# A change to a kernel

A Trainium2 kernel in raw Bass. Each change is traced through the code before it is run; then its result is given, and at the end why.

## The inputs

From the reference program:

~~~python
D_MODEL = 1024
BATCH = 1
SEQ = 512
DEPTH = 1
D_DN = 512
DN_HEADS = 4
DN_HEAD_DIM = 128
CONV_WIDTH = 4
CHUNK = 64
D_ATT = 512
ATT_HEADS = 8
ATT_HEAD_DIM = 64
DILATED_PATTERNS = ((128, 1), (512, 4), (2048, 16))
N_BUCKETS = 32
MAX_DISTANCE = 2048
D_MIX = D_DN + D_ATT
D_IN = 4 * D_DN + 2 * DN_HEADS + 4 * D_ATT
EPS = 1e-6
HEAD_DIM = 64
SWA_HEADS = 8
SWA_KV_HEADS = 2
SWA_GROUP = SWA_HEADS // SWA_KV_HEADS
WINDOW = 128
DIFF_HEADS = 4
DIFF_VDIM = 2 * HEAD_DIM
BLOCK = 128
D_FF = 2816
CONV_WIDTH_2 = 3
RMS_EPS = 1e-6
NEG_INF = -1e30
SWA_Q = SWA_HEADS * HEAD_DIM
SWA_KV = SWA_KV_HEADS * HEAD_DIM
DIFF_QK = DIFF_HEADS * 2 * HEAD_DIM
DIFF_V = DIFF_HEADS * DIFF_VDIM
IN_COLS = SWA_Q + 2 * SWA_KV + 2 * DIFF_QK + DIFF_V + 2 * D_MODEL
_drawn_inputs = setup_inputs
def setup_inputs(seed=0):
    out = dict(first_inputs(seed))
    for name, value in second_inputs(seed + 1).items():
        if name != "x":
            out[name + "_2"] = value
    return out
def setup_inputs(seed=0):
    import zlib
    import numpy as np
    out = dict(_drawn_inputs(seed))
    spreads = {}
    factors = {'q_norm_w': 8.0,
     'k_norm_w': 8.0,
     'norm1_g_2': 8.0,
     'swa_sinks_2': 159.012,
     'diff_lambda_2': 2.68,
     'diff_subln_g_2': 30.997,
     'norm2_g_2': 8.0,
     'conv_b_2': 24.741,
     'final_g_2': 22.953}
    for name, (base, spread) in spreads.items():
        noise = np.random.default_rng([zlib.crc32(name.encode()), seed]).standard_normal(out[name].shape)
        drawn = base * np.exp(spread * noise) if base else spread * noise
        out[name] = __import__('jax').numpy.asarray(drawn.astype(out[name].dtype))
    for name, factor in factors.items():
        out[name] = (out[name] * factor).astype(out[name].dtype)
    return out
~~~

## The kernel

This version passes the check below. Parts that the changes do not touch are left out, as marked.

~~~python
import math
from contextlib import ExitStack
import numpy as np
import concourse.bass as bass
from concourse import mybir
F32 = mybir.dt.float32
F32R = mybir.dt.float32r
ACT = mybir.ActivationFunctionType
ALU = mybir.AluOpType
P = 128
SEQ = 512
D = 1024
KT = D // P
TT = SEQ // P
D_DN, DN_H = 512, 4
ATT_H, HD = 8, 64
# ... lines 17 to 21 left out
BLK = 2048
# ... lines 23 to 31 left out
C_ID, C_ONE, C_INVD, C_INVH, C_BLK, C_TRIU, C_STRIU, C_NM0, C_NMT0, C_LVL = range(10)
# ... lines 33 to 71 left out
def build(nc, a, out, toep):
    with ExitStack() as ctx:
# ... lines 74 to 80 left out
        def sb(name, shape, dt=F32):
            return at(name, shape, dt)[0]
        top[0] = (nc.sbuf_base + 31) // 32 * 32
        raw = [sb(f"raw{s}", [P, BLK]) for s in range(2)]
        whi = [sb(f"whi{s}", [P, BLK], F32R) for s in range(2)]
        wlo = [sb(f"wlo{s}", [P, BLK], F32R) for s in range(2)]
        split_at = top[0]
        hh = sb("h_hi", [P, KT, SEQ], F32R)
        hl = sb("h_lo", [P, KT, SEQ], F32R)
# ... lines 90 to 96 left out
        def m(n):
            return mats[:, n, :]
# ... lines 99 to 103 left out
        qcol, kcol, nw1, dncol, subcol = sc[:, 24:25], sc[:, 25:26], sc[:, 26:34], sc[:, 34:35], sc[:, 35:36]
        g1c, g2c, gfc = sc[:, 36:44], sc[:, 44:52], sc[:, 52:60]
        csil = sc[:, 60:68]
        beta, gdec, gc, egc, tail, bege, glst = (sc[:, 80 + 16 * k:96 + 16 * k] for k in range(7))
# ... lines 108 to 113 left out
        def col(name, n=0):
            return colA[:, ROWS_A[name] + n:ROWS_A[name] + n + 1]
        top[0] = U
        qkv = sb("dn_qkv", [P, 12, SEQ])
        zs = sb("dn_z", [P, 4, SEQ])
        gate = sb("att_gate", [P, 4, SEQ])
        qk_att = sb("att_qk", [P, 8, SEQ])
# ... lines 121 to 126 left out
        cv = [sb(f"conv{s}", [P, SEQ]) for s in range(2)]
# ... lines 128 to 142 left out
        toe = [sb(f"toe{h}", [P, SEQ]) for h in range(ATT_H)]
# ... lines 144 to 149 left out
        ktail = sb("dn_ktail", [P, TT, DN_H, P])
        vb = sb("dn_vb", [P, TT, DN_H, P])
        attnT = sb("dn_attnT", [P, TT, DN_H, P])
        Dk = [sb(f"dn_D{s}", [P, DN_H, P]) for s in range(2)]
        state = sb("dn_state", [P, DN_H, P])
        ends.append(top[0])
        X = at("dn_X", [P, TT, DN_H, P], offset=split_at)[0]
        XT = at("dn_XT", [P, TT, DN_H, P], offset=split_at + 8192)[0]
# ... lines 158 to 167 stand in the diff
        top[0] = U
# ... lines 169 to 202 left out
        bank = [ctx.enter_context(nc.psum_tensor(f"bank{b}", [P, SEQ], F32)) for b in range(8)]
        def four(ap):
            return ap.rearrange("p (h i) -> p h i", h=4)
        def over(ap, n=P):
            return ap.rearrange("p (h o) -> p h o", o=1).to_broadcast([P, 4, n])
# ... lines 208 to 213 left out
        S = Signals()
        def before(tag, what):
            n = int(tag[1])
            if tag[0] == "n":
                return n if what == "rs" else KT * n - KT * (n > 0 and what == "aff")
            return (n - 1) * (4 if what in ("out", "hi", "lo") else 32)
        class Chain:
            def __init__(self, eng, name):
                self.eng, self.sem, self.n = eng, S[name], 0
            def __call__(self, ins):
                ins.then_inc(self.sem, 1)
# ... lines 225 to 232 left out
        w_up = a["w_up_2"][0].rearrange("(k p) c -> p k c", p=P)
# ... lines 234 to 250 stand in the diff
            return range(before // 8, after // 8)
        block = ctx.enter_context(nc.Block())
        @block.sync
        def _(sp):
            def weights(n, dsts, i=0):
                s, use = n % 2, n // 2 + i
                if n >= 2:
                    sp.wait_ge(S["hi_ready"], n - 1 + 2 * i)
                    sp.wait_ge(S["lo_ready"], n - 1 + 2 * i)
                for dst, src in dsts(raw[s]):
                    sp.dma_start(dst, src).then_inc(S[f"raw_full{s}"], 16)
            def cols(w, c, width=256):
                def dsts(r):
                    v = r[:, :].rearrange("p (k c) -> p k c", k=KT)
                    return [(v[:, 4 * h:4 * h + 4, 0:width], w[:, 4 * h:4 * h + 4, bass.ds(c, width)])
                            for h in range(2)]
                return dsts
            sp.dma_start(mats[:, C_ID, :], a["k_mats"][:, 0:P]).then_inc(S["x_in_ident"], 16)
# ... lines 269 to 275 stand in the diff
            for j in range(4):
                weights(N_S1 + j, cols(w_out, 256 * j))
# ... lines 278 to 313 left out
        def start_xt(pool, c):
# ... lines 315 to 317 left out
            pool.tensor_tensor(XT[:, c], XT[:, c], each(ident), ALU.add).then_inc(S["dn_xt0"], 1)
        @block.gpsimd
        def _(pool):
            pool.dma_start(relT[:, :], a["rel_bias"].rearrange("h b -> b h"), allow_slow_non_contiguous=True).then_inc(S["in_rel"], 16)
            pool.dma_start(onehot[:, :], a["k_onehot"]).then_inc(S["in_rel"], 16)
            pool.dma_start(logm[:, :], a["k_logm"].to_broadcast([ATT_H, SEQ + P])).then_inc(S["in_rel"], 16)
            pool.dma_start(rowsM[:, :], a["b_ada_2"].rearrange("o (j p) -> (o j) p", p=P)).then_inc(S["in_rowsM"], 16)
# ... lines 325 to 331 stand in the diff
                pool.dma_start(ada_w[p % 2][:, :], a["w_ada_2"][0, kt * P:(kt + 1) * P, c * D:(c + 1) * D])\
# ... lines 333 to 343 left out
            for n in range(S0_BLOCKS):
                lo(n + 1)
                if n == 3:
# ... lines 347 to 366 stand in the diff
                    pool.wait_ge(S["g_ready"], 1)
                    pool.wait_ge(S["in_masks"], 16)
                if c >= 2:
                    pool.wait_ge(S["dn_grow"], c - 1)
# ... lines 371 to 376 stand in the diff
            pool.wait_ge(S["att_out"], 4)
            pool.dma_start(abase[:, :], a["k_alibi"]).then_inc(S["in_alibi"], 16)
            for n in range(N_S1 + 2, N_S2 + 10):
                lo(n)
# ... lines 381 to 438 left out
        FILL = {dil_steps: (S0_BLOCKS, 25, 32), swa_steps: (N_S2 + 9, GATE_T, 32), diff_steps: (N_S2 + 9, GATE_T, 16)}
        def steps_before(steps, w):
            return steps(w - 1) if w or steps is diff_steps else 0
        def tiles_done(steps, w):
            _, T, units = FILL[steps]
# ... lines 444 to 451 left out
        def evac(eng, T, i=0):
            eng.wait_ge(S[f"evac{T % 4}"], T // 4 + 1 + i)
        @block.tensor
        def _(pe):
            def bank_free(T, i=0):
                if T >= 4:
                    pe.wait_ge(S[f"evac{T % 4}"], T // 4 + i)
            def three(ps, lo, wcol, h_hi, h_lo, start, stop):
# ... lines 460 to 462 left out
                return pe.matmul(ps, wl, h_hi, start=False, stop=stop)
            def gemm(n, T, us=(0, 1), acts=None, ks=KT, stride=256, first=0, ready=None, i=0):
                ah, al = acts or (hh, hl)
                pe.wait_ge(S["lo_ready"], n + 1 + 2 * i)
# ... lines 467 to 478 stand in the diff
                    bank_free(T + k, i)
                    for kt in range(ks):
                        mm = three(ring(T + k)[:, :], n % 2, kt * stride + u * P + first,
                                   ah[:, kt, :], al[:, kt, :], kt == 0, kt == ks - 1)
                    mm.then_inc(S["tile_ready"], 1)
            def norm_sum(tag, b, kt):
                pe.wait_ge(S["rms_sq"], before(tag, "sq") + kt + 1)
                pe.matmul(bank[b][:, :], m(C_INVD), (sq if tag == "n0" else nsq)[kt % 2][:, :],
                          start=kt == 0, stop=kt == KT - 1).then_inc(S["rms_sum"], 1)
# ... lines 488 to 525 left out
            for n in range(S0_BLOCKS):
                if n == 0:
# ... lines 528 to 534 stand in the diff
                        if k == 0:
                            pe.wait_ge(S["brow_ready"], 2)
                        if k >= 2:
# ... lines 538 to 545 stand in the diff
                    mm.then_inc(S["ba_tr"], 1)
# ... lines 547 to 558 left out
            pe.wait_ge(S["v_ready"], 4)
# ... lines 560 to 566 stand in the diff
                units = list(units)
# ... lines 568 to 570 left out
                def qk(g):
                    if g >= len(maps):
                        return
                    if g >= 2:
                        pe.wait_ge(S["att_s"], before(tag, "s") + g - 1)
# ... lines 576 to 578 left out
                def turn(w):
                    pe.wait_ge(S["att_p"], before(tag, "p") + w + 1)
                    if w >= 2:
                        pe.wait_ge(S["att_pT"], before(tag, "pT") + w - 1)
# ... lines 583 to 617 left out
            pe.wait_ge(S["in_masks"], 16)
# ... lines 619 to 625 stand in the diff
                    pe.wait_ge(S["dn_dtb"], c - 1)
                pe.matmul(bank[c % 2][:, :], m(C_ONE), P1[:, c % 2].rearrange("p h i -> p (h i)"), start=True, stop=True)\
# ... lines 628 to 633 stand in the diff
                if c >= 1:
                    pe.wait_ge(S["dn_at"], 2 * c)
                tok = slice(c * P, (c + 1) * P)
                for h in range(DN_H):
# ... lines 638 to 641 left out
                for b, f in ((4, 4), (7, 8)):
# ... lines 643 to 645 left out
                        pe.wait_ge(S["dn_x"], c)
# ... lines 647 to 652 stand in the diff
                    mm = pe.transpose(bank[7][:, h * P:(h + 1) * P], AT[:, c, h, :], ident)
# ... lines 654 to 678 left out
            for c in range(TT):
                pe.wait_ge(S["dn_upd"], 4 * (N_LVL - 1) + c + 1)
                if c >= 1:
                    pe.wait_ge(S["dn_u"], c)
                    pe.wait_ge(S["dn_w"], c)
                for h in range(DN_H):
                    pe.matmul(bank[6][:, h * P:(h + 1) * P], XT[:, c, h, :], vb[:, c, h, :], start=True, stop=True)
# ... lines 686 to 691 stand in the diff
                    pe.wait_ge(S["dn_s"], c)
# ... lines 693 to 702 stand in the diff
                    pe.wait_ge(S["dn_u"], 4)
                    pe.wait_ge(S["dn_w"], 4)
# ... lines 705 to 724 stand in the diff
            norm_sum("n1", 2, 6)
            norm_sum("n1", 2, 7)
            gemm(N_S2, T_S2, ready=(S["rms_lo"], before("n1", "lo") + 1))
# ... lines 728 to 806 left out
        def _(act):
            link = Chain(act, "act_chain")
# ... lines 809 to 830 left out
            act.dma_start(dtb, a["dt_bias"].to_broadcast([P, DN_H])).then_inc(S["in_small"], 16)
            act.dma_start(alog, a["a_log"].to_broadcast([P, DN_H])).then_inc(S["in_small"], 16)
# ... lines 833 to 837 left out
            def hi(n, i=0):
# ... lines 839 to 845 stand in the diff
                act.activation(buf[kt % 2][:, :], src, ACT.Square).then_inc(S["rms_sq"], 1)
            def rsqrt(ps, y, yy, done):
                act.preload_act_table_set("natural_log_exp_and_others")
                link(act.activation(yy, ps, ACT.Ln, bias=eps))
                link(act.activation(y, yy, ACT.Exp, scale=-0.5))
                act.activation(yy, y, ACT.Square).then_inc(S[done], 1)
            act.wait_ge(S["scal_done"], 1)
            for kt in range(KT):
                act.wait_ge(S["xT_ready"], kt + 1)
                squares("n0", kt, xT[:, kt, :], sq)
# ... lines 856 to 861 stand in the diff
            act.wait_ge(S["scal_done"], 2)
# ... lines 863 to 869 stand in the diff
                    act.dma_start(toep, brow[:, :].rearrange("h (o x) -> h o x", o=1).to_broadcast([ATT_H, P, SEQ + P]))\
                        .then_inc(S["toep_out"], 16)
                ts = tiles_of(n)
# ... lines 873 to 887 stand in the diff
                    act.activation(sq[k % 2][:, :], src, ACT.Square).then_inc(S["sq_done"], 1)
                if n >= 1:
                    for k in norm_of(n - 1):
                        act.wait_ge(S["sum_done"], k + 1)
# ... lines 892 to 898 stand in the diff
                    act.activation(sl, sl, ACT.Ln, bias=1.0)
# ... lines 900 to 902 left out
            def attention(tag, units, tail):
# ... lines 904 to 907 left out
                def exps(w):
                    if w >= len(units):
                        return
                    for g in range(M * w, M * w + M):
                        n = maps[g]["k"].shape[-1]
                        stat = st[g % 4]
                        act.wait_ge(S["att_s"], before(tag, "s") + g + 1)
# ... lines 915 to 935 left out
            attention("a1", units_a1(), lambda w: gate_tiles(dil_steps, w))
# ... lines 937 to 939 left out
            for c in range(TT):
# ... lines 941 to 945 left out
                for h in range(DN_H):
                    ins = act.activation(Dk[c % 2][:, h, :], bank[c % 2][:, h * P:(h + 1) * P], ACT.Relu,
# ... lines 948 to 952 left out
                for h in range(DN_H):
                    ps = bank[4][:, h * P:(h + 1) * P]
                    act.activation(kbe[:, c, h, :], ps, ACT.Copy, scale=bege[:, 4 * c + h:4 * c + h + 1])
                    ins = act.activation(ktail[:, c, h, :], ps, ACT.Copy, scale=tail[:, 4 * c + h:4 * c + h + 1])
                ins.then_inc(S["dn_kv"], 1)
                act.wait_ge(S["dn_ktr"], 2 * c + 2)
                for h in range(DN_H):
                    ins = act.activation(vb[:, c, h, :], bank[7][:, h * P:(h + 1) * P], ACT.Copy,
                                         scale=beta[:, 4 * c + h:4 * c + h + 1])
                ins.then_inc(S["dn_kv"], 1)
            for T in range(29, 33):
                evac(act, T)
            act.activation(zs[:, :, :], zs[:, :, :], ACT.Silu).then_inc(S["gate_silu"], 1)
            act.activation(gate[:, :, :], gate[:, :, :], ACT.Silu).then_inc(S["gate_silu"], 1)
            act.preload_act_table_set("natural_log_exp_and_others")
# ... lines 968 to 1010 stand in the diff
                        act.wait_ge(S["tile_ready"], T + 1)
                        for k in range(2):
                            r = slice(64 * k, 64 * k + 64)
                            ins = act.activation(q_a2[r, t, :], ring(T)[r, :], ACT.Copy,
                                                 scale=HD ** -0.5 / SWA_SLOPES[2 * t + k])
                        ins.then_inc(S[f"evac{T % 4}"], 1)
                    elif j in (3, 4):
                        act.wait_ge(S["tile_ready"], T + 1)
                        act.activation(q_a3[:, t - 6, :], ring(T)[:, :], ACT.Copy,
                                       scale=HD ** -0.5 / DIFF_SLOPES[t - 6]).then_inc(S[f"evac{T % 4}"], 1)
# ... lines 1021 to 1043 left out
            for k in range(KT):
                act.activation(hh[:, k, :], branch_out(k), ACT.Copy).then_inc(S["att_hi"], 1)
            for j in range(4):
# ... lines 1047 to 1051 left out
                for q in (2 * j, 2 * j + 1):
                    act.wait_ge(S["merged_ready"], q + 1)
                    act.activation(mh[:, q, :], mS[q % 2][:, :], ACT.Copy).then_inc(S["mg_hi"], 1)
            for j in range(4):
                hi(N_S4 + j + 1)
# ... lines 1057 to 1073 stand in the diff
            hi(N_S6 + 10)
            for kt in range(KT):
                act.wait_ge(S["x3_ready"], kt + 1)
                squares("n3", kt, xT[:, kt, :], nsq)
            act.wait_ge(S["rms_sum"], before("n3", "sum") + KT)
            rsqrt(bank[0][:, :], nry[0][:, :], nry[1][:, :], "rms_rs")
            for t in range(TT):
                act.wait_ge(S["y_tr"], 2 * t + 1)
                act.activation(y_tok[:, t, 0:512], bank[(2 * t + 1) % 8][:, :], ACT.Copy).then_inc(S["y_out0"], 1)
        @block.vector
        def _(dve):
            link = Chain(dve, "dve_chain")
            def rest(dst, src, high, done):
                return dve.tensor_tensor(dst, src, high.bitcast(F32), ALU.subtract).then_inc(S[done], 1)
            def newton(ps, y, yy, done=None):
                ins = dve.scalar_tensor_tensor(yy, ps, eps, yy, op0=ALU.add, op1=ALU.mult)
                if done:
                    ins.then_inc(S[done[0]], 1)
                    dve.wait_ge(S[done[0]], done[1])
                else:
                    link(ins)
                link(dve.scalar_tensor_tensor(yy, yy, -3.0, y, op0=ALU.add, op1=ALU.mult))
# ... lines 1096 to 1112 left out
            def norm_h(tag, g, z, buf):
                for kt in range(KT + 1):
                    if 2 <= kt < KT:
                        dve.wait_ge(S["rms_lo"], before(tag, "lo") + kt - 1)
                    if kt < KT:
                        dve.scalar_tensor_tensor(buf[kt % 2][:, :], xT[:, kt, :], g[:, kt:kt + 1], z,
                                                 op0=ALU.mult, op1=ALU.mult).then_inc(S["rms_hf"], 1)
                    if kt >= 1:
                        dve.wait_ge(S["rms_hi"], before(tag, "hi") + kt)
                        rest(hl[:, kt - 1, :], buf[(kt - 1) % 2][:, :], hh[:, kt - 1, :], "rms_lo")
# ... lines 1123 to 1129 left out
            for k in range(2):
                ins = dve.tensor_tensor_reduce(out=lamrow[:, 128 * k:128 * k + 64], in0=lamrow[:, 128 * k:128 * k + 64],
# ... lines 1132 to 1139 left out
            def ada():
# ... lines 1141 to 1145 left out
                if kt == 0:
                    if c >= 2:
                        dve.wait_ge(S["ada_fold"], c - 1)
                    ins = dve.tensor_scalar(acc, ada_w[p % 2][:, :], csil[:, 0:1], None, ALU.mult)
                else:
                    dve.wait_ge(S["ada_piece"], p)
                    ins = dve.scalar_tensor_tensor(acc, ada_w[p % 2][:, :], csil[:, kt:kt + 1], acc, op0=ALU.mult, op1=ALU.add)
                ins.then_inc(S["ada_piece"], 1)
# ... lines 1154 to 1172 stand in the diff
                        dve.wait_ge(S["tile_ready"], T + 1)
                        dst = qk_att[:, T - 13, :] if n < 11 else v_att[:, T - 21, :]
                        dve.tensor_copy(dst, ps[:, :]).then_inc(S[f"evac{T % 4}"], 1)
                for _ in range(ADA_STEP.get(n, 0)):
                    ada()
                if n >= 1:
                    for k in norm_of(n - 1):
                        dve.wait_ge(S["rs_done"], k + 1)
                        newton(bank[2 + k % 2][:, :], ry[k % 2][:, :], ryy[k % 2][:, :], ("nt_done", k + 1))
                        if k < 8:
                            t, g = qkv[:, k, :], -0.5 * P ** -0.5 if k < 4 else -0.5
                        else:
# ... lines 1185 to 1191 stand in the diff
                    link(dve.tensor_tensor(x4(sa), ba_tok[:, :, 4:8],
                                           dtb.rearrange("p (o h) -> p o h", o=1).to_broadcast([P, TT, DN_H]), ALU.add))
# ... lines 1194 to 1200 stand in the diff
                                             ea.rearrange("p (o h) -> p o h", o=1).to_broadcast([P, TT, DN_H]),
# ... lines 1202 to 1205 left out
            def attention(tag, units, bias_wait, tail):
# ... lines 1207 to 1210 left out
                def scores(w):
                    if w >= len(units):
                        return
                    if w >= 2:
                        dve.wait_ge(S["att_p"], before(tag, "p") + w - 1)
                    for g in range(M * w, M * w + M):
# ... lines 1217 to 1224 left out
                        if mp["sink"] is None:
                            ins = dve.tensor_scalar(stat[:, 1:2], stat[:, 0:1], -mp["slope"], None, ALU.mult)
                        else:
                            ins = dve.tensor_scalar(stat[:, 1:2], stat[:, 0:1], mp["sink"], -mp["slope"], ALU.max, ALU.mult)
                        ins.then_inc(S["att_s"], 1)
                def probs(w):
                    n = units[w]["n"] * P
                    p = p_[w % 2][:, 0:n]
                    for k in range(M):
# ... lines 1234 to 1240 left out
                        if k == 0:
                            if w >= 2:
                                dve.wait_ge(S["att_t"], before(tag, "t") + w - 1)
                            ins = dve.tensor_scalar(p, s, stat[:, 3:4], None, ALU.mult)
# ... lines 1245 to 1276 left out
            for g, row, scale in ((g1c, ROWS_A["norm1_g"], 8), (g2c, ROWS_A["norm2_g"], 32)):
                link(dve.scalar_tensor_tensor(g, modc[:, scale:scale + 8], 1.0, colA[:, row:row + 8], op0=ALU.add, op1=ALU.mult))
                ins = dve.tensor_scalar(g, g, -0.5, None, ALU.mult)
# ... lines 1280 to 1285 left out
            for c in range(TT):
                four_c = slice(4 * c, 4 * c + 4)
                tok = slice(c * P, (c + 1) * P)
# ... lines 1289 to 1307 left out
                dve.tensor_tensor(X[:, c], X[:, c], each(ident), ALU.add).then_inc(S["dn_x"], 1)
            def masked(l, c):
                dve.wait_ge(S["dn_p1"], 4 * l + c + 1)
                dve.tensor_tensor(P1[:, c], four(bank[c % 2][:, :]), each(m(C_LVL + l)), ALU.mult).then_inc(S["dn_p1s"], 1)
            def update(l, c):
# ... lines 1313 to 1315 left out
                dve.tensor_tensor(XT[:, c], XT[:, c], four(bank[4 + c % 2][:, :]), ALU.subtract).then_inc(S["dn_upd"], 1)
# ... lines 1317 to 1322 left out
            for c in range(TT):
                dve.wait_ge(S["dn_uw"], c + 1)
# ... lines 1325 to 1359 stand in the diff
                    dve.wait_ge(S["tile_ready"], T + 1)
                    dve.tensor_tensor(xT[:, kt, :], xT[:, kt, :], ring(T)[:, :], ALU.add).then_inc(S[f"evac{T % 4}"], 1)
            dve.wait_ge(S["rms_rs"], before("n1", "rs") + 1)
# ... lines 1363 to 1365 left out
            for j in range(9):
                for T in (T_S2 + 2 * j, T_S2 + 2 * j + 1):
                    t = T - T_S2
                    ps = ring(T)
                    if j in (2, 5, 6, 7, 8):
                        dve.wait_ge(S["tile_ready"], T + 1)
                    if t == 4:
                        for g in range(2):
                            for half in range(2):
                                ins = dve.tensor_copy(k_a2[64 * half:64 * half + 64, g, :], ps[64 * g:64 * g + 64, :])
                        ins.then_inc(S[f"evac{T % 4}"], 1)
# ... lines 1377 to 1474 left out
    toep = nc.dram_tensor("bias_rows", (ATT_H, P, SEQ + P), F32, kind="Internal").ap()
# ... lines 1476 to 1478 left out
~~~

## The check

Each version is built for the chip and then run in the instruction-level simulator with its race detector on. The run must end, and the outputs must be finite and agree with the reference within bounds. A version can fail by a data race, a semaphore race, a deadlock, NaN or inf, wrong values, a read of memory that it has not written, or a refusal by the build. The simulator fills memory that was never written with NaN and refuses most reads of bytes that still belong to an earlier tile. The race detector takes semaphore waits and drains, with what follows from them, as order. Queue order serves between TensorE's matmuls and transposes, except in the row-tile case below; on another engine it does not order a compute instruction's write after an earlier compute instruction's read, whatever the distance. It also counts as data races, when nothing orders them, two engines on one PSUM bank and 32-partition quadrant, reads included; two matmuls from different row tiles of one tiling mode into one bank and quadrant; and two Pool instructions in which different Q7 cores both read or both write the same 16 partitions, the cores being counted from each operand's start partition. A wait on an engine's compute instruction covers its earlier compute instructions. Most reads of SBUF or PSUM bytes last written under another tensor's name are refused, padding included.

## Change 1, to the kernel above

~~~diff
--- before.py
+++ after.py
@@ -158,10 +158,10 @@
         AT = at("dn_AT", [P, TT, DN_H, P], offset=split_at + 24576)[0]
         P1 = at("dn_P1", [P, TT, DN_H, P], offset=split_at + 16384)[0]
         top[0] = V
+        mixf = [sb(f"mixf{s}", [P, SEQ]) for s in range(2)]
         s_a1 = [sb(f"s_a1{s}", [P, SEQ]) for s in range(2)]
         p_a1 = [sb(f"p_a1{s}", [P, SEQ]) for s in range(2)]
         pT_a1 = [sb(f"pT_a1{s}", [P, SEQ]) for s in range(2)]
-        mixf = [sb(f"mixf{s}", [P, SEQ]) for s in range(2)]
         nsq = [sb(f"nsq{s}", [P, SEQ]) for s in range(2)]
         nry = [sb(f"nry{s}", [P, SEQ]) for s in range(2)]
         nhf = [sb(f"nhf{s}", [P, SEQ]) for s in range(2)]
@@ -234,17 +234,19 @@
         w_dn = a["w_down_2"][0].rearrange("(k p) c -> p k c", p=P)
         N_S1, N_S2, N_S3, N_S4, N_S5, N_S6 = 17, 21, 38, 42, 46, 68
         T_S1, T_S2, T_S3, T_S4, T_S5 = 33, 41, 75, 91, 99
-        ADA_STEP = {1: 1, 2: 1, 3: 1, 4: 1, 5: 1, 6: 2} | {n: 4 for n in range(7, 13)}
+        ADA_STEP = {n: 1 for n in range(1, 7)} | {n: 3 for n in range(7, 12)}
         ADA_S0 = sum(ADA_STEP.values())
-        OFFS = [256 * n for n in range(6)] + [2048] + [2056 + 256 * n for n in range(6)] + [1536, 1792] \
+        OFFS = [2048] + [256 * n for n in range(6)] + [2056 + 256 * n for n in range(6)] + [1536, 1792] \
             + [2056 + 256 * n for n in (6, 7)]
         S0_BLOCKS = 13
         def norm_of(n):
-            if n < 4:
-                return [2 * n, 2 * n + 1]
+            if 1 <= n < 5:
+                return [2 * n - 2, 2 * n - 1]
             return [8 + 2 * (n - 7), 9 + 2 * (n - 7)] if 7 <= n < 11 else []
+        def used(buf, n):
+            return buf[:, :] if n else buf[:, :].rearrange("p (k c) -> p k c", k=KT)[:, :, 0:P]
         def tiles_of(n):
-            return [2 * n, 2 * n + 1] if n < 6 else [12] if n == 6 else [13 + 2 * (n - 7), 14 + 2 * (n - 7)]
+            return [0] if n == 0 else [2 * n - 1, 2 * n] if n < 7 else [13 + 2 * (n - 7), 14 + 2 * (n - 7)]
         def fold_at(n):
             before = sum(v for k, v in ADA_STEP.items() if k < n - 1)
             after = sum(v for k, v in ADA_STEP.items() if k < n)
@@ -269,7 +271,7 @@
             for t in range(TT):
                 sp.dma_start(x_tok[:, t, :], a["x"][0, t * P:(t + 1) * P, :]).then_inc(S[f"x_in{t}"], 16)
             for n in range(17):
-                if n == 6:
+                if n == 0:
                     weights(n, cols(w_in, OFFS[n], P))
                 else:
                     weights(n, cols(w_in, OFFS[n]))
@@ -325,7 +327,7 @@
             def lo(n, i=0):
                 s = n % 2
                 pool.wait_ge(S["hi_ready"], n + 1 + 2 * i)
-                pool.tensor_tensor(wlo[s][:, :], raw[s][:, :], whi[s][:, :].bitcast(F32), ALU.subtract)\
+                pool.tensor_tensor(used(wlo[s], n), used(raw[s], n), used(whi[s], n).bitcast(F32), ALU.subtract)\
                     .then_inc(S["lo_ready"], 1)
             def ada_load(p):
                 c, kt = divmod(p, KT)
@@ -347,20 +349,20 @@
                     pool.wait_ge(S["toep_out"], 16)
                     pool.wait_ge(S["cols_ready"], 2)
                     pool.wait_ge(S["scal_done"], 2)
-                    for h in range(ATT_H):
-                        pool.dma_start(toe[h][:, :],
-                                       bass.AP(toep.tensor, h * P * (SEQ + P) + P - 1, [[SEQ + P - 1, P], [1, SEQ]]))\
-                            .then_inc(S[f"toe_in{h}"], 16)
-                for _ in range(ADA_STEP.get(n, 0)):
+                if 3 <= n < 3 + ATT_H:
+                    h = n - 3
+                    pool.dma_start(toe[h][:, :],
+                                   bass.AP(toep.tensor, h * P * (SEQ + P) + P - 1, [[SEQ + P - 1, P], [1, SEQ]]))\
+                        .then_inc(S[f"toe_in{h}"], 16)
+                for _ in range(ADA_STEP.get(n - 1, 0)):
                     ada_next()
             lo(S0_BLOCKS + 1)
             for w in range(8):
                 ada_next()
-            for b in range(4):
+            for b in range(3):
                 lo(S0_BLOCKS + 2 + b)
                 for w in range(8):
                     ada_next()
-            pool.wait_ge(S["mod_ready"], 1)
             pool.wait_ge(S["tile_ready"], T_S1)
             for c in range(TT):
                 if c == 0:
@@ -371,6 +373,8 @@
                     pool.wait_ge(S["dn_brow"], c - 1)
                 pool.tensor_tensor(P1[:, c % 2], over(gdec[:, 4 * c:4 * c + 4]), each(m(C_TRIU)), ALU.mult).then_inc(S["dn_gtri"], 1)
                 pool.tensor_tensor(P1[:, 2 + c % 2], over(beta[:, 4 * c:4 * c + 4]), each(ident), ALU.mult).then_inc(S["dn_gtri"], 1)
+                if c == 1:
+                    lo(N_S1 + 1)
                 if c >= 1:
                     start_xt(pool, c - 1)
             start_xt(pool, TT - 1)
@@ -467,12 +471,16 @@
                 if ready:
                     for k in range(len(us)):
                         bank_free(T + k, i)
-                    for kt in range(ks):
-                        pe.wait_ge(ready[0], ready[1] + kt)
+                    order = list(range(ks)) if isinstance(ready, tuple) else [4, 5, 6, 7, 0, 1, 2, 3]
+                    for kt in order:
+                        if isinstance(ready, tuple):
+                            pe.wait_ge(ready[0], ready[1] + kt)
+                        elif kt in ready:
+                            pe.wait_ge(*ready[kt])
                         for k, u in enumerate(us):
                             mm = three(ring(T + k)[:, :], n % 2, kt * stride + u * P + first,
-                                       ah[:, kt, :], al[:, kt, :], kt == 0, kt == ks - 1)
-                            if kt == ks - 1:
+                                       ah[:, kt, :], al[:, kt, :], kt == order[0], kt == order[-1])
+                            if kt == order[-1]:
                                 mm.then_inc(S["tile_ready"], 1)
                     return
                 for k, u in enumerate(us):
@@ -528,7 +536,7 @@
                     pe.wait_ge(S["rms_hf"], before("n0", "hf") + 1)
                     pe.wait_ge(S["xT_ready"], 8)
                     pe.wait_ge(S["cols_ready"], 2)
-                gemm(n, tiles_of(n)[0], (0,) if n == 6 else (0, 1), ready=(S["rms_lo"], before("n0", "lo") + 1) if n == 0 else None)
+                gemm(n, tiles_of(n)[0], (0,) if n == 0 else (0, 1), ready=(S["rms_lo"], before("n0", "lo") + 1) if n == 0 else None)
                 if n >= 1:
                     for k in norm_of(n - 1):
                         pe.wait_ge(S["sq_done"], k + 1)
@@ -538,8 +546,8 @@
                             pe.wait_ge(S["nt_done"], k - 1)
                         pe.matmul(bank[2 + k % 2][:, :], m(C_ONE if k < 8 else C_BLK), sq[k % 2][:, :],
                                   start=True, stop=True).then_inc(S["sum_done"], 1)
-                if n == 7:
-                    evac(pe, 12)
+                if n == 1:
+                    evac(pe, 0)
                     pe.wait_ge(S["brow_ready"], 2)
                     for t in range(TT):
                         mm = pe.transpose(bank[4][:, 8 * t:8 * t + 8], baT[:, t * P:(t + 1) * P], ident[0:8, 0:8])
@@ -560,7 +568,7 @@
             pe.wait_ge(S["norm_done"], 16)
             def dilated_fill(w):
                 gate_steps(dil_steps, w)
-                for c in range(3, 6):
+                for c in range(ADA_S0 // 8, 6):
                     if w == 8 * (c + 1) - ADA_S0 + 1:
                         fold(c)
             def attention(tag, units, tail=None):
@@ -619,7 +627,7 @@
             for T in range(29, 33):
                 evac(pe, T)
             pe.matmul(bank[5][:, 0:16], m(C_TRIU), gdec, start=True, stop=True).then_inc(S["dn_gct"], 1)
-            for c in range(TT):
+            def broadcasts(c):
                 pe.wait_ge(S["dn_gtri"], 2 * c + 2)
                 if c >= 2:
                     pe.wait_ge(S["dn_exp"], c - 1)
@@ -628,6 +636,8 @@
                     .then_inc(S["dn_grow"], 1)
                 pe.matmul(bank[2 + c % 2][:, :], m(C_ONE), P1[:, 2 + c % 2].rearrange("p h i -> p (h i)"),
                           start=True, stop=True).then_inc(S["dn_brow"], 1)
+            broadcasts(0)
+            for c in range(TT):
                 if c == 0:
                     pe.wait_ge(S["dn_egc"], 1)
                     pe.wait_ge(S["mod_ready"], 1)
@@ -647,6 +657,8 @@
                     for h in range(DN_H):
                         mm = pe.transpose(bank[b][:, h * P:(h + 1) * P], qkv[:, f + h, tok], ident)
                     mm.then_inc(S["dn_ktr"], 1)
+                if c + 1 < TT:
+                    broadcasts(c + 1)
                 pe.wait_ge(S["dn_at"], 2 * c + 1)
                 pe.wait_ge(S["dn_kv"], 2 * c + 2)
                 for h in range(DN_H):
@@ -686,6 +698,12 @@
                 for h in range(DN_H):
                     mm = pe.matmul(bank[7][:, h * P:(h + 1) * P], kbe[:, c, h, :], XT[:, c, h, :], start=True, stop=True)
                 mm.then_inc(S["dn_uw"], 1)
+            def out_sum(c):
+                pe.wait_ge(S["dn_osq"], c + 1)
+                if c >= 2:
+                    pe.wait_ge(S["dn_mix"], c - 1)
+                pe.matmul(bank[2 + c % 2][:, :], m(C_INVH), Dk[c % 2][:, :, :].rearrange("p h i -> p (h i)"),
+                          start=True, stop=True).then_inc(S["dn_osum"], 1)
             for c in range(TT):
                 tok = slice(c * P, (c + 1) * P)
                 if c >= 1:
@@ -693,10 +711,10 @@
                     for h in range(DN_H):
                         mm = pe.matmul(bank[0][:, h * P:(h + 1) * P], kbe[:, c, h, :], state[:, h, :], start=True, stop=True)
                     mm.then_inc(S["dn_ws"], 1)
-                pe.wait_ge(S["dn_vn"], c + 1)
+                pe.wait_ge(*((S["dn_vn"], c) if c else (S["dn_u"], 4)))
                 if c < TT - 1:
                     for h in range(DN_H):
-                        mm = pe.matmul(bank[1][:, h * P:(h + 1) * P], ktail[:, c, h, :], P1[:, c % 2, h, :], start=True, stop=True)
+                        mm = pe.matmul(bank[1][:, h * P:(h + 1) * P], ktail[:, c, h, :], vb[:, c, h, :], start=True, stop=True)
                     mm.then_inc(S["dn_su"], 1)
                 ob = (4, 5, 6, 7)[c]
                 if c == 0:
@@ -705,20 +723,14 @@
                 for h in range(DN_H):
                     if c >= 1:
                         pe.matmul(bank[ob][:, h * P:(h + 1) * P], state[:, h, :], qkv[:, h, tok], start=True, stop=False)
-                    mm = pe.matmul(bank[ob][:, h * P:(h + 1) * P], P1[:, c % 2, h, :], attnT[:, c, h, :],
+                    mm = pe.matmul(bank[ob][:, h * P:(h + 1) * P], vb[:, c, h, :], attnT[:, c, h, :],
                                    start=c == 0, stop=True)
                 mm.then_inc(S["dn_o"], 1)
-            for c in range(TT):
-                pe.wait_ge(S["dn_osq"], c + 1)
-                if c >= 2:
-                    pe.wait_ge(S["dn_mix"], c - 1)
-                pe.matmul(bank[2 + c % 2][:, :], m(C_INVH), Dk[c % 2][:, :, :].rearrange("p h i -> p (h i)"),
-                          start=True, stop=True).then_inc(S["dn_osum"], 1)
-            pe.wait_ge(S["dn_lo"], 4)
+                if c >= 1:
+                    out_sum(c - 1)
+            out_sum(TT - 1)
             for j in range(4):
-                if j == 0:
-                    pe.wait_ge(S["att_lo"], before("a1", "lo") + 4)
-                gemm(N_S1 + j, T_S1 + 2 * j)
+                gemm(N_S1 + j, T_S1 + 2 * j, ready=None if j else {4: (S["att_lo"], 4), 0: (S["dn_lo"], 4)})
                 for kt in (2 * j - 2, 2 * j - 1):
                     if kt >= 0:
                         norm_sum("n1", 2, kt)
@@ -839,7 +851,7 @@
                 s = n % 2
                 act.wait_ge(S[f"raw_full{s}"], 32 * (n // 2 + 1) + 32 * i)
                 slot_free(act, n, i)
-                act.activation(whi[s][:, :], raw[s][:, :], ACT.Copy).then_inc(S["hi_ready"], 1)
+                act.activation(used(whi[s], n), used(raw[s], n), ACT.Copy).then_inc(S["hi_ready"], 1)
             def squares(tag, kt, src, buf):
                 if kt >= 2:
                     act.wait_ge(S["rms_sum"], before(tag, "sum") + kt - 1)
@@ -856,6 +868,7 @@
             hi(0)
             act.wait_ge(S["rms_sum"], before("n0", "sum") + KT)
             rsqrt(bank[0][:, :], ry[0][:, :], ryy[0][:, :], "rms_rs")
+            hi(1)
             for kt in range(KT):
                 act.wait_ge(S["rms_hf"], before("n0", "hf") + kt + 1)
                 act.activation(hh[:, kt, :], h_f1[kt % 2][:, :], ACT.Copy).then_inc(S["rms_hi"], 1)
@@ -863,7 +876,6 @@
             act.activation(lams[:, 2:4], lams[:, 0:2], ACT.Exp).then_inc(S["lam_exp"], 1)
             act.wait_ge(S["cols_ready"], 1)
             act.activation(csil, colA[:, ROWS_A["c"]:ROWS_A["c"] + 8], ACT.Silu).then_inc(S["csil_ready"], 1)
-            hi(1)
             for n in range(S0_BLOCKS):
                 if n == 1:
                     act.wait_ge(S["brow_ready"], 2)
@@ -873,15 +885,15 @@
                 for T in ts:
                     if T == ts[-1]:
                         hi(n + 2)
-                    if n < 6:
+                    if 1 <= n < 7:
                         evac(act, T)
-                        act.activation(qkv[:, T, :], cv[T % 2][:, :], ACT.Silu).then_inc(S["silu_done"], 1)
+                        act.activation(qkv[:, T - 1, :], cv[T % 2][:, :], ACT.Silu).then_inc(S["silu_done"], 1)
                 for k, T in zip(norm_of(n), ts):
                     if k >= 2:
                         act.wait_ge(S["sum_done"], k - 1)
-                    if n < 6:
-                        act.wait_ge(S["silu_done"], T + 1)
-                        src = qkv[:, T, :]
+                    if n < 7:
+                        act.wait_ge(S["silu_done"], T)
+                        src = qkv[:, T - 1, :]
                     else:
                         evac(act, T)
                         src = qk_att[:, T - 13, :]
@@ -892,7 +904,7 @@
                         if k >= 2:
                             act.wait_ge(S["norm_done"], k - 1)
                         rsqrt(bank[2 + k % 2][:, :], ry[k % 2][:, :], ryy[k % 2][:, :], "rs_done")
-                if n == 9:
+                if n == 4:
                     act.wait_ge(S["ba_pre"], 1)
                     act.activation(ea, alog, ACT.Exp)
                     link(act.activation(sl, sb_, ACT.Exp, scale=-1.0))
@@ -968,43 +980,40 @@
             for c in range(TT):
                 act.wait_ge(S["dn_uw"], c + 1)
                 act.activation(kbe[:, c], four(bank[7][:, :]), ACT.Copy).then_inc(S["dn_w"], 1)
-            def osq1(c):
-                act.wait_ge(S["dn_o"], c + 1)
-                if c >= 2:
-                    act.wait_ge(S["dn_osum"], c - 1)
-                act.activation(Dk[c % 2][:, :, :], four(bank[4 + c][:, :]), ACT.Square).then_inc(S["dn_osq"], 1)
-            for p in range(4):
-                act.wait_ge(S["att_mix"], p + 1)
-                act.activation(hh[:, 4 + p, :], qk_att[:, p, :], ACT.Copy).then_inc(S["att_hi"], 1)
-            osq1(0)
-            osq1(1)
-            for c in range(TT):
-                act.wait_ge(S["dn_osum"], c + 1)
+            for c in range(TT + 1):
+                if c < TT:
+                    act.wait_ge(S["att_mix"], c + 1)
+                    act.activation(hh[:, 4 + c, :], qk_att[:, c, :], ACT.Copy).then_inc(S["att_hi"], 1)
+                    act.wait_ge(S["dn_o"], c + 1)
+                    if c >= 2:
+                        act.wait_ge(S["dn_osum"], c - 1)
+                    act.activation(Dk[c % 2][:, :, :], four(bank[4 + c][:, :]), ACT.Square).then_inc(S["dn_osq"], 1)
                 if c >= 1:
-                    act.wait_ge(S["dn_mix"], c)
-                rsqrt(four(bank[2 + c % 2][:, :]), ktail[:, 0], ktail[:, 1], "dn_ors")
-                if c + 2 < TT:
-                    osq1(c + 2)
-                act.wait_ge(S["dn_mix"], c + 1)
-                act.activation(hh[:, 0:4, c * P:(c + 1) * P], four(mixf[c % 2][:, :]), ACT.Copy).then_inc(S["dn_hi"], 1)
+                    e = c - 1
+                    act.wait_ge(S["dn_osum"], e + 1)
+                    rsqrt(four(bank[2 + e % 2][:, :]), ktail[:, 0], ktail[:, 1], "dn_ors")
+                    act.wait_ge(S["dn_mix"], e + 1)
+                    act.activation(hh[:, 0:4, e * P:(e + 1) * P], four(mixf[e % 2][:, :]), ACT.Copy).then_inc(S["dn_hi"], 1)
             for j in range(4):
                 if j >= 1:
                     hi(N_S1 + j + 1)
                 for kt in (2 * j, 2 * j + 1):
                     evac(act, T_S1 + kt)
                     squares("n1", kt, xT[:, kt, :], nsq)
-            def norm_h(tag, shift):
+            def norm_h(tag, shift, n):
                 act.wait_ge(S["rms_sum"], before(tag, "sum") + KT)
                 rsqrt(bank[2][:, :], nry[0][:, :], nry[1][:, :], "rms_rs")
+                hi(n)
                 for kt in range(KT):
                     act.wait_ge(S["rms_hf"], before(tag, "hf") + kt + 1)
                     act.activation(nhf[kt % 2][:, :], nhf[kt % 2][:, :], ACT.Identity,
                                    bias=modc[:, shift + kt:shift + kt + 1]).then_inc(S["rms_aff"], 1)
                     act.wait_ge(S["rms_aff"], before(tag, "aff") + kt + 1)
                     act.activation(hh[:, kt, :], nhf[kt % 2][:, :], ACT.Copy).then_inc(S["rms_hi"], 1)
-            norm_h("n1", 0)
+            norm_h("n1", 0, N_S2 + 1)
             for j in range(9):
-                hi(N_S2 + j + 1)
+                if j >= 1:
+                    hi(N_S2 + j + 1)
                 for T in (T_S2 + 2 * j, T_S2 + 2 * j + 1):
                     t = T - T_S2
                     if j < 2:
@@ -1057,17 +1066,16 @@
                 for kt in (2 * j, 2 * j + 1):
                     evac(act, T_S4 + kt)
                     squares("n2", kt, xT[:, kt, :], nsq)
-            norm_h("n2", 24)
+            norm_h("n2", 24, N_S5 + 1)
             with act.Fori(0, 11) as i:
                 for s in range(2):
-                    hi(N_S5 + s + 1, i)
                     T = T_S5 + 2 * s
                     evac(act, T, i)
                     act.activation(fg[s][:, :], fc[s][:, :], ACT.Gelu).then_inc(S["f_gelu"], 1)
+                    hi(N_S5 + s + 2, i)
                     evac(act, T + 1, i)
                     act.activation(fh[:, bass.ds(s + 2 * i, 1), :].rearrange("p k c -> p (k c)"), ff[s][:, :], ACT.Copy)\
                         .then_inc(S["f_hi"], 1)
-            hi(N_S6 + 1)
             with act.Fori(0, 4) as i:
                 for s in range(2):
                     hi(N_S6 + 2 + s, i)
@@ -1154,19 +1162,20 @@
             for n in range(S0_BLOCKS):
                 for T in tiles_of(n):
                     ps = ring(T)
-                    if n < 6:
+                    if 1 <= n < 7:
                         y = cv[T % 2]
                         dve.wait_ge(S["tile_ready"], T + 1)
-                        if T >= 2:
-                            dve.wait_ge(S["silu_done"], T - 1)
-                        link(dve.tensor_scalar(y[:, :], ps[:, :], col("conv_w", 36 + T), None, ALU.mult))
+                        q = T - 1
+                        if q >= 2:
+                            dve.wait_ge(S["silu_done"], q - 1)
+                        link(dve.tensor_scalar(y[:, :], ps[:, :], col("conv_w", 36 + q), None, ALU.mult))
                         for k in range(1, 4):
-                            ins = dve.scalar_tensor_tensor(y[:, k:], ps[:, 0:SEQ - k], col("conv_w", 12 * (3 - k) + T), y[:, k:],
+                            ins = dve.scalar_tensor_tensor(y[:, k:], ps[:, 0:SEQ - k], col("conv_w", 12 * (3 - k) + q), y[:, k:],
                                                            op0=ALU.mult, op1=ALU.add)
                             if k < 3:
                                 link(ins)
                         ins.then_inc(S[f"evac{T % 4}"], 1)
-                    elif n == 6:
+                    elif n == 0:
                         dve.wait_ge(S["tile_ready"], T + 1)
                         dve.tensor_copy(baT[:, :], ps[0:8, :]).then_inc(S[f"evac{T % 4}"], 1)
                     else:
@@ -1185,7 +1194,7 @@
                             t, g = qk_att[:, k - 8, :], qcol if k < 12 else kcol
                         dve.scalar_tensor_tensor(t, t, g, ryy[k % 2][:, :], op0=ALU.mult, op1=ALU.mult)\
                             .then_inc(S["norm_done"], 1)
-                if n == 8:
+                if n == 3:
                     dve.wait_ge(S["ba_tr"], 1)
                     link(dve.tensor_copy(ba_tok, bank[4][:, 0:32].rearrange("p (c e) -> p c e", c=TT)))
                     x4 = lambda ap: ap.rearrange("p (c h) -> p c h", c=TT)
@@ -1194,7 +1203,7 @@
                     dve.tensor_scalar(sr, sa, 0.0, None, ALU.max)
                     link(dve.tensor_scalar(sb_, sa, -1.0, None, ALU.mult))
                     dve.tensor_tensor(sb_, sb_, sa, ALU.max).then_inc(S["ba_pre"], 1)
-                if n == 10:
+                if n == 5:
                     dve.wait_ge(S["ba_act"], 1)
                     link(dve.tensor_tensor(sr, sr, sl, ALU.add))
                     dve.scalar_tensor_tensor(x4(gdec), x4(sr), -1.0,
@@ -1325,35 +1334,37 @@
                 dve.tensor_copy(vb[:, c], four(bank[6][:, :])).then_inc(S["dn_u"], 1)
             dve.wait_ge(S["dn_u"], 4)
             dve.wait_ge(S["gate_silu"], 2)
-            for c in range(TT):
-                if c == 0:
-                    dve.tensor_copy(P1[:, 0], vb[:, 0]).then_inc(S["dn_vn"], 1)
-                else:
-                    dve.wait_ge(S["dn_ws"], c)
-                    dve.tensor_tensor(P1[:, c % 2], vb[:, c], four(bank[0][:, :]), ALU.subtract).then_inc(S["dn_vn"], 1)
-                dve.tensor_tensor(qk_att[:, c, :], qk_att[:, c, :], gate[:, c, :], ALU.mult).then_inc(S["att_mix"], 1)
+            for c in range(TT + 1):
+                if c < TT:
+                    if c >= 1:
+                        dve.wait_ge(S["dn_ws"], c)
+                        dve.tensor_tensor(vb[:, c], vb[:, c], four(bank[0][:, :]), ALU.subtract).then_inc(S["dn_vn"], 1)
+                    dve.tensor_tensor(qk_att[:, c, :], qk_att[:, c, :], gate[:, c, :], ALU.mult).then_inc(S["att_mix"], 1)
                 if c < TT - 1:
                     dve.wait_ge(S["dn_su"], c + 1)
                     if c == 0:
                         dve.tensor_copy(state[:, :, :], four(bank[1][:, :])).then_inc(S["dn_s"], 1)
                     else:
                         dve.wait_ge(S["dn_o"], c + 1)
-                        link(dve.tensor_tensor(state[:, :, :], state[:, :, :], over(glst[:, 4 * c:4 * c + 4]), ALU.mult))
-                        dve.tensor_tensor(state[:, :, :], state[:, :, :], four(bank[1][:, :]), ALU.add).then_inc(S["dn_s"], 1)
+                        for h in range(DN_H):
+                            ins = dve.scalar_tensor_tensor(state[:, h, :], state[:, h, :], glst[:, 4 * c + h:4 * c + h + 1],
+                                                           bank[1][:, h * P:(h + 1) * P], op0=ALU.mult, op1=ALU.add)
+                        ins.then_inc(S["dn_s"], 1)
                     dve.wait_ge(S["dn_s"], c + 1)
-            for c in range(TT):
-                tok = slice(c * P, (c + 1) * P)
-                dve.wait_ge(S["att_hi"], c + 1)
-                rest(hl[:, 4 + c, :], qk_att[:, c, :], hh[:, 4 + c, :], "att_lo")
-                dve.wait_ge(S["dn_ors"], c + 1)
-                newton(four(bank[2 + c % 2][:, :]), ktail[:, 0], ktail[:, 1])
-                if c >= 2:
-                    dve.wait_ge(S["dn_hi"], c - 1)
-                mx4 = four(mixf[c % 2][:, :])
-                link(dve.scalar_tensor_tensor(mx4, four(bank[4 + c][:, :]), dncol, ktail[:, 1], op0=ALU.mult, op1=ALU.mult))
-                dve.tensor_tensor(mx4, mx4, zs[:, 0:4, tok], ALU.mult).then_inc(S["dn_mix"], 1)
-                dve.wait_ge(S["dn_hi"], c + 1)
-                rest(hl[:, 0:4, tok], mx4, hh[:, 0:4, tok], "dn_lo")
+                if c >= 1:
+                    e = c - 1
+                    tok = slice(e * P, (e + 1) * P)
+                    dve.wait_ge(S["att_hi"], e + 1)
+                    rest(hl[:, 4 + e, :], qk_att[:, e, :], hh[:, 4 + e, :], "att_lo")
+                    dve.wait_ge(S["dn_ors"], e + 1)
+                    newton(four(bank[2 + e % 2][:, :]), ktail[:, 0], ktail[:, 1])
+                    if e >= 2:
+                        dve.wait_ge(S["dn_hi"], e - 1)
+                    mx4 = four(mixf[e % 2][:, :])
+                    link(dve.scalar_tensor_tensor(mx4, four(bank[4 + e][:, :]), dncol, ktail[:, 1], op0=ALU.mult, op1=ALU.mult))
+                    dve.tensor_tensor(mx4, mx4, zs[:, 0:4, tok], ALU.mult).then_inc(S["dn_mix"], 1)
+                    dve.wait_ge(S["dn_hi"], e + 1)
+                    rest(hl[:, 0:4, tok], mx4, hh[:, 0:4, tok], "dn_lo")
             for j in range(4):
                 for kt in (2 * j, 2 * j + 1):
                     T = T_S1 + kt
~~~

### Trace

**Step 1. The hunks in order.**
- 158: `mixf` moves to the start of region V; `s_a1`, `p_a1`, `pT_a1` shift up 4 KiB.
- 234: `ADA_STEP` changes; the 128-wide block becomes n=0; `norm_of`, `tiles_of` are renumbered; `used` is added.
- 269: narrow load at n=0.
- 325, 839: `lo`, `hi` go through `used`.
- 347: one `toe` DMA per n; `ada_next` lags one block; `range(3)`; the Pool wait on `mod_ready` is removed.
- 371: `lo(N_S1 + 1)` moves into the `P1` loop at c=1.
- 467: `gemm` takes a dict `ready`, kt order 4..7, 0..3.
- 528, 538: narrow gemm at n=0; bank 4 transposes at n=1.
- 560: folds start at `ADA_S0 // 8`.
- 619 to 647: `broadcasts(c + 1)` is issued early (banks 0 to 3).
- 686 to 705: `out_sum` is interleaved; `vb` replaces `P1`; first S1 gemm uses the dict.
- 856, 863: `hi(1)` moves earlier.
- 873, 892: ScalarE renumbering; `ba_pre` block at n=4.
- 968: ScalarE output loops are merged; `norm_h` calls `hi(n)`.
- 1057: `hi` moves inside the Fori.
- 1154 to 1194: VectorE renumbering; blocks at n=3 and n=5.
- 1325: VectorE loops are merged; `vb` is updated in place; `state` by head.

**Step 2. Stage 0 indices.** n=1..6 gives T=1..12, q=0..11; n=7 gives T=13, 14. VectorE overwrites `cv[T % 2]` after `silu_done >= q - 1`, the Silu of q−2, same parity. The Square waits on `silu_done >= T`, which is q+1. `used` covers columns 0:128 of each k, exactly what `cols(..., P)` loads and the `us=(0,)` gemm reads. The n=1 transposes wait on `evac0 >= 1`, the `baT` copy, and `brow_ready >= 2`. Bank 4 is read at n=3; its next writer is left out.

**Step 3. Ada counts.** Old sum: 5+2+24 = 31, plus 8+32 = 71 calls, so calls beyond 48 already do nothing. New: 6+15 = 21; Pool makes 21+8+24 = 53 calls, enough for 48 pieces. `fold_at` covers c=0 at n=8 (6→9) and c=1 at n=11 (15→18); `21 // 8 = 2` starts the rest at w = 4, 12, 20, 28, all below 32. Six folds remain. Pool loading lags by one block: VectorE `ada()` at n needs at most a load that follows `lo(n + 2)`, which needs `hi(n + 2)`, issued by ScalarE before the last tile of n and needing gemm n and the load of `raw`, which waits on `hi(n)` and `lo(n)`. No cycle appears; `ada_next` is left out.

**Step 4. `lo` sequence and the removed `mod_ready` wait.** Pool runs lo 1..17, then 18 at c=1, then `range(19, ...)`: unbroken. `lo(18)` needs `hi(18)`, whose position is left out. Does the `P1` write (at `split_at + 16384`, over `hl`) need `mod_ready`? `tile_ready >= 33` covers all TensorE reads of `hl`; VectorE writes to `hl` precede those gemms. Any other alias is not printed.

**Step 5. Early broadcasts.** `broadcasts(c + 1)` waits on `dn_gtri >= 2c + 4`, `dn_exp` and `dn_dtb >= c`. Pool at c+1 waits on `dn_grow`, `dn_brow >= c`, already issued. For c=1, `dn_gtri >= 6` follows `lo(18)` and `start_xt(0)`; TensorE iteration 0 has been issued by then. `broadcasts(1)` writes banks 1 and 3 after the `if c == 0` waits on `dn_egc` and `mod_ready`, as before, but now ahead of that trip's waits on `dn_at >= 1` and `dn_kv >= 2`. This holds on the printed lines.

**Step 6. `vb` in place.** VectorE writes `vb[:, c]` after `dn_ws >= c`, a later TensorE instruction than the bank 6 matmul that read it; its own earlier copy is covered by `dn_u >= 4`. TensorE waits on `dn_vn >= c`, increments now being c=1..3. For c=0, `dn_u >= 4` serves. Bank 0 is rewritten after `dn_s >= c`, which follows the subtract of c−1. Bank 1 likewise. The `state` update has one PSUM tensor input and an SBUF pointer scalar, writes disjoint heads, and waits on `dn_o >= c + 1`. Legal and ordered.

**Step 7. `ktail` as scratch.** `rsqrt(..., ktail[:, 0], ktail[:, 1])` now runs inside the scan. TensorE reads `ktail[:, c]` for c=0, 1, 2 in the `dn_su` matmul. The first rsqrt (e=0) waits on `dn_osum >= 1`; `out_sum(0)` is issued at the end of TensorE c=1, after the reads of `ktail[:, 0]` and `ktail[:, 1]`, and the wait covers the earlier ones. `ktail[:, 2]` is untouched. The removed `dn_mix >= c` wait is replaced by `dn_mix >= e + 1` at the end of the previous trip. Closed.

**Step 8. Deadlock in the merged loops.**
- c=0: TensorE gives su1, o1; VectorE mix1, s1; ScalarE hi1, osq1.
- c=1: ws1, vn1, su2, o2, osum1; VectorE s2; ScalarE osq2, ors1; VectorE `dn_mix` 1; `dn_hi` 1.
- c=2: ws2 (s2); VectorE, done with e=0, gives vn2; su3, o3, osum2; ScalarE osq3 needs osum1; ors2.
- c=3: `out_sum(2)` needs osq3 and `dn_mix >= 1`; `out_sum(3)` needs osq4 and mix2. All are reachable.

Every wait is met by an earlier step.

**Step 9. Banks in that loop.** ScalarE squares bank 4+e; VectorE reads it after `dn_ors`, later on ScalarE. Bank 2+e%2: ScalarE read, then VectorE after `dn_ors`, then TensorE rewrite after `dn_mix >= c - 1`. `Dk[c % 2]` is rewritten after `dn_osum >= c - 1`. `mixf[e % 2]` rewrite against VectorE's own `rest` read of e−2: `rest(e−2)` precedes the linked instructions in `newton`, whose waits cover it. The new address of `mixf` aliases region V; what held those bytes, and what `s_a1` now overlaps, is left out.

**Step 10. `hh`, `hl` over X, XT, P1, AT.** X occupies `hh[:, 0:4]`, XT `hh[:, 4:8]`, P1 `hl[:, 0:4]`, AT `hl[:, 4:8]`. `hh[:, 4 + c]` is written after `att_mix`, which follows `dn_u >= 4`, hence the last XT read. `hl[:, 0:4, tok]` is now written during the scan, over P1; the scan no longer reads P1, which step 6 accounts for. AT and X are last used before the `dn_uw` matmuls as far as printed.

**Step 11. First S1 gemm.** `bank_free` and kt=4 with `att_lo >= 4` now precede `dn_lo >= 4`. Could the matmul write `ring(33)`, `ring(34)` while an engine still reads that bank? The definition of `ring` is left out; printed uses of banks 2 and 3 by `norm_sum` and others beside gemms point to banks 4..7, so T=33, 34 give banks 5, 6. VectorE reads bank 4+e for e=1, 2 before `rest(..., "att_lo")` of e=3, so `att_lo >= 4` covers them and, through `dn_ors`, the ScalarE squares. Bank 7 (e=3) is read later, but T=35 follows `dn_lo >= 4`. `start` falls on kt=4, `stop` on kt=3, one group per bank. `before("a1", "lo")` is 0, matching the constant 4.

**Step 12. Later `hi` calls.** `hi(22)` moves into `norm_h`; j=1.. continues at 23. `hi(47)` likewise; the Fori gives 48, 49 at i=0 and 68, 69 at i=10, so `hi(N_S6 + 1)` = 69 is rightly dropped. `hi(n + 2)` after the Gelu needs gemm n finished, which VectorE likely evacuates without waiting on later ScalarE work (its loop is left out); `hi(47)` needs gemm 45, done before `rms_sum`.

**Step 13. Weighing.** No printed line yields a certain fault. Possible ones rest on omitted lines: the shifted region V, the removed `mod_ready` wait, the place of `hi(18)`. The riskiest new access is the early S1 matmul into banks 5 and 6, closed by `pe.wait_ge(*ready[kt])` on `att_lo >= 4`; next is the `ktail` scratch write, closed by `act.wait_ge(S["dn_osum"], e + 1)`. The version is expected to pass.

Verdict before the run: it passes the check (chance of passing: 66 in 100).

### Result

The version passed the check.

## Why change 1 passed

A near version read memory that it had not written, or went out of bounds:

~~~text
RuntimeError: Attempt to read data for sbuf tensor raw0_49 (id: 6) accessed memory that's partially uninitialized
~~~

From that version to this one:

~~~diff
--- before.py
+++ after.py
@@ -244,4 +244,6 @@
                 return [2 * n - 2, 2 * n - 1]
             return [8 + 2 * (n - 7), 9 + 2 * (n - 7)] if 7 <= n < 11 else []
+        def used(buf, n):
+            return buf[:, :] if n else buf[:, :].rearrange("p (k c) -> p k c", k=KT)[:, :, 0:P]
         def tiles_of(n):
             return [0] if n == 0 else [2 * n - 1, 2 * n] if n < 7 else [13 + 2 * (n - 7), 14 + 2 * (n - 7)]
@@ -326,5 +328,5 @@
                 s = n % 2
                 pool.wait_ge(S["hi_ready"], n + 1 + 2 * i)
-                pool.tensor_tensor(wlo[s][:, :], raw[s][:, :], whi[s][:, :].bitcast(F32), ALU.subtract)\
+                pool.tensor_tensor(used(wlo[s], n), used(raw[s], n), used(whi[s], n).bitcast(F32), ALU.subtract)\
                     .then_inc(S["lo_ready"], 1)
             def ada_load(p):
@@ -850,5 +852,5 @@
                 act.wait_ge(S[f"raw_full{s}"], 32 * (n // 2 + 1) + 32 * i)
                 slot_free(act, n, i)
-                act.activation(whi[s][:, :], raw[s][:, :], ACT.Copy).then_inc(S["hi_ready"], 1)
+                act.activation(used(whi[s], n), used(raw[s], n), ACT.Copy).then_inc(S["hi_ready"], 1)
             def squares(tag, kt, src, buf):
                 if kt >= 2:
~~~

The most fragile place is the move of the narrow weight block to n=0. `weights(n, cols(w_in, OFFS[n], P))` loads only `v[:, 4 * h:4 * h + 4, 0:width]` with width 128, so of each 256-column group of `raw0` half stays unwritten: 8 × 128 = 1024 of the 2048 columns per partition. In the kernel before the change the narrow block was n=6, and `raw[0]` had already been filled in full by blocks 0, 2 and 4, so the whole-buffer reads `raw[s][:, :]` in `hi` and `lo` met only written bytes. At n=0 the narrow load is the first write to `raw0`.

The rule comes from the check and the message: most reads of bytes never written are refused, among them the read of `raw0` here. The near version kept the whole-buffer reads and stopped with "raw0_49 ... partially uninitialized". The message names no instruction; the reader is likely the ScalarE copy in `hi(0)`, since `lo` waits on `hi_ready` first.

This version holds through `used(buf, n)`, which for n=0 returns `[:, :, 0:P]` of the same `"p (k c) -> p k c"` view, in both `hi` and `lo`. The `us=(0,)` gemm starts at `kt * stride + first` and likely reads only those columns. On a chip the extra columns would likely go unused (not run).

The trace in hindsight. Step 2 decided it: `used` covers columns 0:128 of each k, matching `cols(..., P)`. The trace closed this in one line, did not say why the earlier whole-buffer read had been safe, and step 13 ranked the S1 matmul as riskier. Step 11 contains one false inference, that `ring` is banks 4..7. TensorE transposes into bank 4 at n=1, and VectorE reads bank 4 at n=3 only after the tiles T=3..6, one for each value of `T % 4`, are ready; a ring that held bank 4 would have overwritten those transposes, so the banks 5 and 6 given for T=33 and 34 are unsupported. The pass shows only that the early S1 matmul raced with nothing in the simulated run. Steps 3, 4, 9 and 12 rested on left-out lines (`ada_next`, the place of `hi(18)`, region V, `slot_free`); step 11 inferred `ring` as banks 4..7. The pass settles, for the simulated run, the shifted region V, the removed `mod_ready` wait and the place of `hi(18)`.

To carry over. When a reordering makes a partial load the first write to a reused staging buffer, check that every reader of that trip takes the same sub-view as the load, since earlier full loads no longer cover the remainder.
